# A change to a kernel

A Trainium2 kernel in raw Bass. Each change is traced through the code before it is run; then its result is given, and at the end why.

## The inputs

From the reference program:

~~~python
D_MODEL = 1024
BATCH = 1
SEQ = 512
DEPTH = 2
CHUNK = 64
LEFT_CHUNKS = 8
BAND = LEFT_CHUNKS + 1
N_HEADS = 16
HEAD_DIM = D_MODEL // N_HEADS
D_ATT = N_HEADS * HEAD_DIM
REL_CLIP = 128
N_REL = 2 * REL_CLIP + 1
D_RNN = ((4 * D_MODEL // 3 + 127) // 128) * 128
RNN_BLOCKS = 16
RNN_BLOCK_DIM = D_RNN // RNN_BLOCKS
CONV_WIDTH = 4
LRU_C = 8.0
D_FF = ((8 * D_MODEL // 3 + 127) // 128) * 128
EPS = 1e-6
IN_SPLITS = (D_RNN, 2 * D_RNN, 2 * D_RNN + D_ATT, 2 * D_RNN + 2 * D_ATT,
             2 * D_RNN + 3 * D_ATT, 2 * D_RNN + 3 * D_ATT + D_MODEL)
D_IN = 2 * D_RNN + 3 * D_ATT + 2 * D_MODEL
kernel_name = "hybrid_rglru_chunkattn_macaron"
_drawn_inputs = setup_inputs
def setup_inputs(seed: int = 0) -> dict:
    key = jax.random.key(seed)
    ks = jax.random.split(key, 32)
    nrm = lambda k, shape, scale: jax.random.normal(k, shape, jnp.float32) * scale
    gain = lambda k, shape: 1.0 + 0.02 * jax.random.normal(k, shape, jnp.float32)
    u = jax.random.uniform(ks[9], (DEPTH, D_RNN), jnp.float32, minval=0.9, maxval=0.999)
    a0 = u ** (1.0 / LRU_C)
    return {
        "x": nrm(ks[0], (BATCH, SEQ, D_MODEL), 1.0),
        "norm_ffn1": gain(ks[1], (DEPTH, D_MODEL)),
        "ffn1_w_gate": nrm(ks[2], (DEPTH, D_MODEL, D_FF), D_MODEL ** -0.5),
        "ffn1_w_up": nrm(ks[3], (DEPTH, D_MODEL, D_FF), D_MODEL ** -0.5),
        "ffn1_w_down": nrm(ks[4], (DEPTH, D_FF, D_MODEL), D_FF ** -0.5),
        "norm_mix": gain(ks[5], (DEPTH, D_MODEL)),
        "w_in": nrm(ks[6], (DEPTH, D_MODEL, D_IN), D_MODEL ** -0.5),
        "gate_bias": nrm(ks[7], (DEPTH, 2 * D_MODEL), 0.01),
        "conv_w": nrm(ks[8], (DEPTH, CONV_WIDTH, D_RNN), CONV_WIDTH ** -0.5),
        "conv_b": nrm(ks[10], (DEPTH, D_RNN), 0.01),
        "rg_w_a": nrm(ks[11], (DEPTH, RNN_BLOCKS, RNN_BLOCK_DIM, RNN_BLOCK_DIM), RNN_BLOCK_DIM ** -0.5),
        "rg_b_a": nrm(ks[12], (DEPTH, D_RNN), 0.01),
        "rg_w_x": nrm(ks[13], (DEPTH, RNN_BLOCKS, RNN_BLOCK_DIM, RNN_BLOCK_DIM), RNN_BLOCK_DIM ** -0.5),
        "rg_b_x": nrm(ks[14], (DEPTH, D_RNN), 0.01),
        "rg_lambda": jnp.log(a0) - jnp.log1p(-a0),
        "w_up_a": nrm(ks[15], (DEPTH, D_RNN, D_MODEL), D_RNN ** -0.5),
        "q_gain": gain(ks[16], (DEPTH, HEAD_DIM)),
        "k_gain": gain(ks[17], (DEPTH, HEAD_DIM)),
        "rel_table": nrm(ks[18], (DEPTH, N_HEADS, N_REL), 0.1),
        "w_up_b": nrm(ks[19], (DEPTH, D_ATT, D_MODEL), D_ATT ** -0.5),
        "w_out": nrm(ks[20], (DEPTH, D_MODEL, D_MODEL), D_MODEL ** -0.5),
        "norm_ffn2": gain(ks[21], (DEPTH, D_MODEL)),
        "ffn2_w_gate": nrm(ks[22], (DEPTH, D_MODEL, D_FF), D_MODEL ** -0.5),
        "ffn2_w_up": nrm(ks[23], (DEPTH, D_MODEL, D_FF), D_MODEL ** -0.5),
        "ffn2_w_down": nrm(ks[24], (DEPTH, D_FF, D_MODEL), D_FF ** -0.5),
    }
def setup_inputs(seed=0):
    import zlib
    import numpy as np
    out = dict(_drawn_inputs(seed))
    spreads = {}
    factors = {'norm_ffn1': 4.392,
     'norm_mix': 5.79,
     'gate_bias': 8.0,
     'rg_b_a': 23.293,
     'rg_b_x': 8.0,
     'q_gain': 8.0,
     'k_gain': 8.0,
     'rel_table': 7.362,
     'norm_ffn2': 4.984,
     'conv_b': 3.129}
    for name, (base, spread) in spreads.items():
        noise = np.random.default_rng([zlib.crc32(name.encode()), seed]).standard_normal(out[name].shape)
        drawn = base * np.exp(spread * noise) if base else spread * noise
        out[name] = __import__('jax').numpy.asarray(drawn.astype(out[name].dtype))
    for name, factor in factors.items():
        out[name] = (out[name] * factor).astype(out[name].dtype)
    return out
~~~

## The kernel

This version passes the check below. Parts that the changes do not touch are left out, as marked.

~~~python
from contextlib import ExitStack
import numpy as np
import concourse.bass as bass
from concourse import mybir
F32, F32R = mybir.dt.float32, mybir.dt.float32r
ACT, ALU = mybir.ActivationFunctionType, mybir.AluOpType
P = 128
D, S, DEPTH = 1024, 512, 2
HEADS, HD, CHUNK = 16, 64, 64
REL_CLIP, CONV, LRU_C, EPS = 128, 4, 8.0, 1e-6
RNN = ((4 * D // 3 + P - 1) // P) * P
RB = RNN // 16
FF = ((8 * D // 3 + P - 1) // P) * P
KD, KR, KF, KS = D // P, RNN // P, FF // P, S // P
PAIR = 2 * P
TURNS = FF // PAIR
SLOTS, AHEAD = 4, 3
CW = 4 * PAIR
XR0, YR0, Q0 = 0, RNN, 2 * RNN
K0, V0, G0 = Q0 + D, Q0 + 2 * D, Q0 + 3 * D
BANDS = [(m, g, k) for m in range(KR) for g in range(2) for k in (m - 1, m, m + 1) if 0 <= k < KR]
BPC = CW // P
RG_CHUNKS = -(-len(BANDS) // BPC)
G8 = [(0, 4), (4, 8)]
# ... lines 25 to 27 left out
UP_A = [G11A, G11A, G11B, G11B]
XR_CHUNKS = (KR // 2) * len(G8) + 1
FFN_CHUNKS = TURNS * 4 + (KD // 2) * len(G22)
MIX_CHUNKS = 2 * XR_CHUNKS + RG_CHUNKS + sum(map(len, UP_A)) + 2 * KD + 2 * KD + KD + KD + KD
CHUNKS = 2 * FFN_CHUNKS + MIX_CHUNKS
BEFORE_ATTENTION = FFN_CHUNKS + MIX_CHUNKS - 2 * KD
PAR, NPAR = {}, 0
for _name, _n in (("ffn1", KD), ("mix", KD), ("ffn2", KD), ("gate", 2 * KD), ("conv_w", CONV * KR), ("conv_b", KR),
                  ("b_a", KR), ("b_x", KR), ("lam", KR), ("q_gain", 1), ("k_gain", 1)):
    PAR[_name] = NPAR
    NPAR += _n
RELW = 2 * REL_CLIP + 1
RELPAD = 3 * P - 1
RELROW = 5 * P
TURNED = [(4, 0, KS * P, (0,)), (5, KS * P, KS * P, (1, 3)), (7, 2 * KS * P, 2 * P, (2,))]
HALF_LN2 = 0.5 * float(np.log(2.0))
TINY = 1e-37
PER_TURN = {"hi_made": 4, "lo_made": 4, "chunk_begun": 4, "for_act": 2, "for_dve": 2, "split_hi": 2, "split_lo": 2,
            **{f"bank_read{b}": 1 for b in range(4)}, **{f"raw_loaded{s}": 16 for s in range(SLOTS)}}
PER_LAYER = {
    "hi_made": CHUNKS, "lo_made": CHUNKS, "chunk_begun": CHUNKS, "for_act": 184, "for_dve": 148,
    "square_made": 3 * KD + 2 * KD, "square_used": 3 * KD + 2 * KD, "rstd_made": 3,
    "to_split": 3 * KD + KR + KD, "split_hi": 106, "split_lo": 98,
    "conv_begun": KR, "gated": KR, "tanh_made": KR, "logs_made": KR, "diff_made": KR, "drive_made": KR,
    "conv_step": 2 * KR, "scan_step": 2 * KR, "soft_step": 18, "lam_exp": 1, "decay_made": 1,
    "ga_used": KD, "qk_made": 2 * KD, "qk_rstd": 2 * KD, "band_masked": 1, "q_placed": HEADS + 2,
    "exp_made": HEADS * KS, "prob_made": HEADS * KS, "inv_made": HEADS,
    "bank_read0": 49, "bank_read1": 46, "bank_read2": 56, "bank_read3": 56, "bank_read4": 38, "bank_read5": 38,
    "bank_read6": 30, "bank_read7": 38,
    **{f"raw_loaded{s}": 16 * CHUNKS // SLOTS for s in range(SLOTS)},
    "band_loaded0": 16 * HEADS, "band_loaded1": 16 * HEADS, "par_loaded": 16}
class Count:
    def __init__(self, start):
        self.n, self.loops = start, {}
# ... lines 62 to 71 left out
    def step(self, sem, by=1):
        self.all[self.names[id(sem)]].n += by
    def made(self, sem, by=1):
        self.step(sem, by)
        return by
    def now(self, sem, back=0):
        self.step(sem, -back)
        v = self.all[self.names[id(sem)]].value()
        self.step(sem, back)
        return v
    def next(self, sem, by=1):
        self.step(sem, by)
        return self.now(sem)
    def enter(self, kind, table, reg, first=0):
        self.open[kind] = (table, first, {n: c.n for n, c in self.all.items()})
        for n, c in self.all.items():
            c.loops[kind] = (reg, table.get(n, 0))
            c.n -= first * table.get(n, 0)
    def leave(self, kind, passes):
        table, first, before = self.open.pop(kind)
        for n, c in self.all.items():
            per = table.get(n, 0)
            made = c.n + first * per - before[n]
            assert made in (0, per), (kind, n, made, per)
            c.n = before[n] + made * (passes - first)
            del c.loops[kind]
def trunk(nc, x_in, w_gate1, w_up1, w_down1, w_in, rg_band, w_up_a, w_up_b, w_out, w_gate2, w_up2, w_down2,
          params, rel_rev, out):
    rel_rows = nc.dram_tensor("rel_rows", (DEPTH * HEADS, RELROW), F32)
    rel_band = nc.dram_tensor("rel_band", (DEPTH * HEADS, P, S), F32)
    ctx = ExitStack()
    with ctx:
        def sb(name, shape, dt=F32):
            return ctx.enter_context(nc.sbuf_tensor(name, shape, dt))
        def sem(name):
            return ctx.enter_context(nc.semaphore(name))
        x = sb("x", [P, KD, S])
        h_hi, h_lo = sb("h_hi", [P, KD, S], F32R), sb("h_lo", [P, KD, S], F32R)
        raw = sb("raw", [P, SLOTS, CW])
        whi, wlo = sb("whi", [P, SLOTS, CW], F32R), sb("wlo", [P, SLOTS, CW], F32R)
        tmp = sb("tmp", [P, 2, S])
        square = sb("square", [P, 2, S])
        rstd = square[:, 0, :]
        ident, ones, ones_head = sb("ident", [P, P]), sb("ones", [P, P]), sb("ones_head", [P, P])
        par = sb("par", [P, NPAR])
        decay = sb("decay", [P, 2, KR])
        soft = sb("soft", [P, 4, KR])
        qg = sb("qg", [P, 1])
        carrier = sb("carrier", [1, HEADS * KS])
        mx, total, inv = sb("mx", [P, 2, KS]), sb("total", [P, 2, KS]), sb("inv", [P, 2, KS])
        def views(*parts):
            made = []
            with ExitStack() as scope:
                for n, (name, shape, dt) in enumerate(parts):
                    made.append(scope.enter_context(nc.sbuf_tensor(name, shape, dt)))
            return made
        R = KR * S
        act_hi, act_lo, gate, _ = views(("act_hi", [P, KF, S], F32R), ("act_lo", [P, KF, S], F32R),
                                        ("gate", [P, 2, S], F32), ("pad_f", [P, 2048], F32))
# ... lines 131 to 134 left out
        TRI = P * (KS * (KS + 1) // 2)
# ... lines 136 to 148 left out
        ps = ctx.enter_context(nc.psum_tensor("ps", [P, 8, S], F32))
        hi_made, lo_made, chunk_begun = sem("hi_made"), sem("lo_made"), sem("chunk_begun")
        raw_loaded = [sem(f"raw_loaded{s}") for s in range(SLOTS)]
        for_act, for_dve = sem("for_act"), sem("for_dve")
        bank_read = [sem(f"bank_read{b}") for b in range(8)]
        square_made, square_used, rstd_made = sem("square_made"), sem("square_used"), sem("rstd_made")
        to_split, split_hi, split_lo = sem("to_split"), sem("split_hi"), sem("split_lo")
        conv_begun, conv_step, gated, tanh_made = sem("conv_begun"), sem("conv_step"), sem("gated"), sem("tanh_made")
        logs_made, diff_made, drive_made = sem("logs_made"), sem("diff_made"), sem("drive_made")
# ... lines 158 to 161 left out
        band_loaded = [sem(f"band_loaded{n}") for n in range(2)]
        par_loaded = sem("par_loaded")
        counted = {
            "hi_made": hi_made, "lo_made": lo_made, "chunk_begun": chunk_begun, "for_act": for_act,
            "for_dve": for_dve, "square_made": square_made, "square_used": square_used, "rstd_made": rstd_made,
            "to_split": to_split, "split_hi": split_hi, "split_lo": split_lo, "conv_begun": conv_begun,
            "conv_step": conv_step, "gated": gated, "tanh_made": tanh_made, "logs_made": logs_made,
# ... lines 169 to 172 left out
            **{f"bank_read{b}": bank_read[b] for b in range(8)},
            **{f"raw_loaded{s}": raw_loaded[s] for s in range(SLOTS)},
            **{f"band_loaded{n}": band_loaded[n] for n in range(2)}}
        par_free = sem("par_free")
        x_loaded, rel_loaded, rel_padded, rel_stored, consts_made = (
            sem("x_loaded"), sem("rel_loaded"), sem("rel_padded"), sem("rel_stored"), sem("consts_made"))
        out_made, out_stored = sem("out_made"), sem("out_stored")
        STARTS = {"lo_made": SLOTS}
        def counts(**starts):
            return Counts(counted, {**STARTS, **starts})
        def mix_bank(n):
            return 2 + n % 6
        XR_T, RG_T, YR_T, UA_T, G_T, QK_T, V_T, UB_T, OUT_T = np.cumsum(
# ... lines 186 to 188 left out
        def _(sp):
            C = counts(lo_made=0)
# ... lines 191 to 198 left out
            def rows(w, kt):
                return w.rearrange("l (k p) n -> p (l k) n", p=P)
            def pairs(w, kt, l, col, n_pairs, groups):
                v_ = rows(w, kt)
                for j in range(n_pairs):
                    for a, b in (groups[j] if isinstance(groups[0], list) else groups):
                        load(v_[:, bass.ds(l * kt + a, b - a), col + j * PAIR:col + (j + 1) * PAIR], (b - a, PAIR))
            def ffn(w_gate, w_up, w_down, l):
                g_, u_ = rows(w_gate, KD), rows(w_up, KD)
                with sp.Fori(0, TURNS) as i:
                    C.enter("turn", PER_TURN, i)
                    for w in (g_, u_):
                        for a, b in G8:
                            load(w[:, bass.ds(l * KD + a, 4), bass.ds(i * PAIR, PAIR)], (4, PAIR))
                    C.leave("turn", TURNS)
                pairs(w_down, KF, l, 0, KD // 2, G22)
            sp.dma_start(x_tok[:, :, :], x_in.rearrange("b (t p) d -> p (b t) d", p=P)).then_inc(x_loaded, 16)
            sp.dma_start(rel_t[:, RELPAD:RELPAD + RELW], rel_rev).then_inc(rel_loaded, 16)
            with sp.Fori(0, DEPTH) as l:
                C.enter("layer", PER_LAYER, l)
                sp.wait_ge(par_free, l + 1)
                sp.dma_start(par[:, :].rearrange("p (a n) -> p a n", a=1),
                             params.rearrange("l p n -> p l n")[:, bass.ds(l, 1), :]).then_inc(par_loaded, 16)
                ffn(w_gate1, w_up1, w_down1, l)
                win = rows(w_in, KD)
# ... lines 224 to 262 left out
        def _(pool):
            C = counts()
# ... lines 265 to 307 left out
        def _(act):
            C = counts()
            place = [0]
            def ring(n=1):
                for _ in range(n):
                    s = place[0] % SLOTS
                    place[0] += 1
                    act.wait_ge(chunk_begun, C.next(chunk_begun))
                    act.wait_ge(raw_loaded[s], C.next(raw_loaded[s], 16))
                    nc.scalar.activation(whi[:, s, :], raw[:, s, :], ACT.Copy).then_inc(hi_made, C.made(hi_made))
            def col(name, j=0):
                return par[:, PAR[name] + j:PAR[name] + j + 1]
            def read(b, dst, func, **how):
                act.wait_ge(for_act, C.next(for_act))
                nc.scalar.activation(dst, ps[:, b, :], func, **how).then_inc(bank_read[b], C.made(bank_read[b]))
            def hi_of(dst, src):
                act.wait_ge(to_split, C.next(to_split))
                nc.scalar.activation(dst, src, ACT.Copy).then_inc(split_hi, C.made(split_hi))
            def squared(t, src):
                act.wait_ge(square_used, C.next(square_used))
                nc.scalar.activation(square[:, t % 2, :], src, ACT.Square).then_inc(square_made, C.made(square_made))
            def summed(ahead):
                C.step(square_used, ahead)
                act.wait_ge(square_used, C.now(square_used))
                C.step(square_used, -ahead)
            def norm():
                act.preload_act_table_set("natural_log_exp_and_others")
                summed(2)
                nc.scalar.activation(rstd, ps[:, 0, :], ACT.Ln, scale=1.0 / D, bias=EPS
                    ).then_inc(bank_read[0], C.made(bank_read[0]))
                act.wait_ge(bank_read[0], C.now(bank_read[0]))
                nc.scalar.activation(rstd, rstd, ACT.Exp, scale=-0.5).then_inc(rstd_made, C.made(rstd_made))
                for t in range(KD):
                    hi_of(h_hi[:, t, :], tmp[:, t % 2, :])
            def ffn():
                with act.Fori(0, TURNS) as i:
                    C.enter("turn", PER_TURN, i)
                    ring(2)
                    for m in range(2):
                        read(m, gate[:, m, :], ACT.Silu)
                    ring(2)
                    for m in range(2):
                        C.step(bank_read[2 + m])
                        act.wait_ge(bank_read[2 + m], C.now(bank_read[2 + m]))
                        nc.scalar.activation(
                            act_hi[:, :, :].rearrange("p k s -> p (k s)")[:, bass.ds((i * 2 + m) * S, S)],
                            tmp[:, m, :], ACT.Copy).then_inc(split_hi, C.made(split_hi))
                    C.leave("turn", TURNS)
                for j in range(KD // 2):
                    ring(len(G22))
                    for t in (2 * j, 2 * j + 1):
                        C.step(bank_read[4 + t % 4])
                        act.wait_ge(bank_read[4 + t % 4], C.now(bank_read[4 + t % 4]))
                        squared(t, x[:, t, :])
            act.wait_ge(rel_padded, 1)
            act.dma_start(rel_rows[:, :], rel_t[:, :]).then_inc(rel_stored, 16)
            act.wait_ge(rel_stored, 16)
            act.dma_start(rel_band[:, :, :], bass.AP(rel_rows, P - 1, [[RELROW, DEPTH * HEADS], [-1, P], [1, S]])
                          ).then_inc(rel_stored, 16)
            for t in range(KD):
                C.step(bank_read[t])
                act.wait_ge(bank_read[t], C.now(bank_read[t]))
                squared(t, x[:, t, :])
            ring(AHEAD)
            with act.Fori(0, DEPTH) as l:
                C.enter("layer", PER_LAYER, l)
                C.step(par_loaded, 16)
                norm()
                C.step(soft_step, 2)
                act.wait_ge(soft_step, C.now(soft_step))
                nc.scalar.activation(soft[:, 1, :], soft[:, 1, :], ACT.Exp, scale=-1.0
                    ).then_inc(lam_exp, C.made(lam_exp))
                C.step(soft_step, 16)
                ffn()
                norm()
                def conv_init(t):
                    act.wait_ge(for_act, C.next(for_act))
                    nc.scalar.activation(
                        u[:, t, :], ps[:, mix_bank(XR_T + t), :], ACT.Identity,
                        scale=col("conv_w", (CONV - 1) * KR + t), bias=col("conv_b", t)
                            ).then_inc(conv_begun, C.made(conv_begun))
                    C.step(bank_read[mix_bank(XR_T + t)])
# ... lines 390 to 517 left out
                for t in range(KD):
                    if t % 2 == 0:
                        ring(2)
                    C.step(bank_read[mix_bank(OUT_T + t)])
                    act.wait_ge(bank_read[mix_bank(OUT_T + t)], C.now(bank_read[mix_bank(OUT_T + t)]))
                    squared(t, x[:, t, :])
                norm()
                ffn()
                C.leave("layer", DEPTH)
            for t in range(KS):
                act.wait_ge(for_act, C.next(for_act))
                nc.scalar.activation(y_tok[:, t, 0:S], ps[:, 2 * t, :], ACT.Copy).then_inc(out_made, 1)
        @block.vector
        def _(dve):
            C = counts(square_used=2)
            def col(name, j=0):
                return par[:, PAR[name] + j:PAR[name] + j + 1]
            def lo_of(dst, src, hi):
                dve.wait_ge(split_hi, C.next(split_hi))
                nc.vector.tensor_tensor(dst, src, hi.bitcast(F32), ALU.subtract).then_inc(split_lo, C.made(split_lo))
            def added(t):
                dve.wait_ge(square_made, C.next(square_made, 2 if t == 1 else 1))
                if t > 1:
                    dve.wait_ge(square_used, C.now(square_used))
                nc.vector.tensor_tensor(square[:, t % 2, :], square[:, t % 2, :], square[:, (t + 1) % 2, :],
                                        ALU.add).then_inc(square_used, C.made(square_used))
            def squares_behind(t):
                if 2 <= t < KD - 1:
                    added(t - 1)
                if t == KD - 2:
                    added(t)
                if t == KD - 1:
                    C.step(square_made)
                    C.step(square_used, 2)
            def norm(name):
                C.step(bank_read[0])
                dve.wait_ge(rstd_made, C.next(rstd_made))
                def scaled(t):
                    nc.vector.scalar_tensor_tensor(
                        tmp[:, t % 2, :], x[:, t, :], col(name, t), rstd, ALU.mult, ALU.mult
                            ).then_inc(to_split, C.made(to_split))
                scaled(0)
                scaled(1)
                for t in range(KD):
                    lo_of(h_lo[:, t, :], tmp[:, t % 2, :], h_hi[:, t, :])
                    if t + 2 < KD:
                        dve.wait_ge(split_lo, C.now(split_lo))
                        scaled(t + 2)
            def ffn():
                with dve.Fori(0, TURNS) as i:
                    C.enter("turn", PER_TURN, i)
                    for m in range(2):
                        C.step(bank_read[m])
                        dve.wait_ge(bank_read[m], C.now(bank_read[m]))
                        dve.wait_ge(split_lo, C.now(split_lo, 1 - m))
                        dve.wait_ge(for_dve, C.next(for_dve))
                        nc.vector.tensor_tensor(tmp[:, m, :], ps[:, 2 + m, :], gate[:, m, :],
                                                                     ALU.mult
                            ).then_inc(bank_read[2 + m], C.made(bank_read[2 + m]))
                    for m in range(2):
                        at = bass.ds((i * 2 + m) * S, S)
                        lo_of(act_lo[:, :, :].rearrange("p k s -> p (k s)")[:, at], tmp[:, m, :],
                              act_hi[:, :, :].rearrange("p k s -> p (k s)")[:, at])
                    C.leave("turn", TURNS)
                for t in range(KD):
                    dve.wait_ge(for_dve, C.next(for_dve))
                    nc.vector.scalar_tensor_tensor(
                        x[:, t, :], ps[:, 4 + t % 4, :], 0.5, x[:, t, :], ALU.mult, ALU.add
                            ).then_inc(bank_read[4 + t % 4], C.made(bank_read[4 + t % 4]))
                    squares_behind(t)
            dve.wait_ge(rel_loaded, 16)
            nc.vector.tensor_copy(rel_t[:, 0:RELPAD],
                                  rel_t[:, RELPAD:RELPAD + 1].to_broadcast([DEPTH * HEADS, RELPAD])
                                  ).then_inc(rel_padded, 1)
            for t in range(KD):
                dve.wait_ge(for_dve, C.next(for_dve))
                nc.vector.tensor_copy(x[:, t, :], ps[:, t, :]).then_inc(bank_read[t], C.made(bank_read[t]))
                squares_behind(t)
            with dve.Fori(0, DEPTH) as l:
                C.enter("layer", PER_LAYER, l)
                dve.wait_ge(par_loaded, C.next(par_loaded, 16))
                lam = par[:, PAR["lam"]:PAR["lam"] + KR]
                neg, z, c, e = (soft[:, n, :] for n in range(4))
                nc.vector.tensor_scalar(neg, lam, -1.0, None, ALU.mult).then_inc(soft_step, C.made(soft_step))
                dve.wait_ge(soft_step, C.now(soft_step))
                nc.vector.tensor_tensor(z, neg, lam, ALU.max).then_inc(soft_step, C.made(soft_step))
                norm("ffn1")
                dve.wait_ge(lam_exp, C.next(lam_exp))
                nc.vector.tensor_scalar(c, z, 2.0, None, ALU.add).then_inc(soft_step, C.made(soft_step))
                dve.wait_ge(soft_step, C.now(soft_step))
                nc.vector.reciprocal(c, c).then_inc(soft_step, C.made(soft_step))
# ... lines 609 to 628 left out
                dve.wait_ge(soft_step, C.now(soft_step))
                nc.vector.tensor_scalar(qg[:, :], col("q_gain"), HD ** -0.5, None, ALU.mult
                    ).then_inc(decay_made, C.made(decay_made))
                ffn()
                norm("mix")
                def conv(t):
                    b = mix_bank(XR_T + t)
                    dve.wait_ge(conv_begun, C.next(conv_begun))
# ... lines 637 to 770 left out
                for t in range(KD):
                    b = mix_bank(OUT_T + t)
                    dve.wait_ge(for_dve, C.next(for_dve))
                    nc.vector.tensor_tensor(x[:, t, :], ps[:, b, :], x[:, t, :], ALU.add
                                            ).then_inc(bank_read[b], C.made(bank_read[b]))
                    squares_behind(t)
                norm("ffn2")
                nc.vector.memset(soft[:, 0, :], 0.0).then_inc(par_free, 1)
                ffn()
                C.leave("layer", DEPTH)
            for t in range(KS):
                dve.wait_ge(for_dve, C.next(for_dve))
                nc.vector.tensor_copy(y_tok[:, t, S:D], ps[:, 2 * t + 1, :]).then_inc(out_made, 1)
        @block.tensor
        def _(pe):
            C = counts()
            place = [0]
            begun = [True]
            def chunk():
                s = place[0] % SLOTS
                place[0] += 1
                pe.wait_ge(lo_made, C.next(lo_made))
                begun[0] = False
                return s
            def product(b, w_hi, w_lo, x_hi, x_lo, start, stop):
                ins = pe.matmul(ps[:, b, :], w_hi, x_lo, start=start, stop=False)
                if not begun[0]:
                    ins.then_inc(chunk_begun, C.made(chunk_begun))
                    begun[0] = True
                pe.matmul(ps[:, b, :], w_hi, x_hi, start=False, stop=False)
                return pe.matmul(ps[:, b, :], w_lo, x_hi, start=False, stop=stop)
            def columns(s, at, m):
                return whi[:, s, at + m * P:at + (m + 1) * P], wlo[:, s, at + m * P:at + (m + 1) * P]
            def pair(groups, kt, banks, hi, lo, ready, wait):
                for g, (a, z) in enumerate(groups):
                    s = chunk()
                    for m, b in enumerate(banks):
                        if g == 0:
                            pe.wait_ge(bank_read[b], C.now(bank_read[b]))
                        for kk in range(a, z):
                            if wait and m == 0:
                                pe.wait_ge(split_lo, C.next(split_lo))
                            ins = product(b, *columns(s, (kk - a) * PAIR, m), hi[:, kk, :], lo[:, kk, :],
                                          kk == 0, kk == kt - 1)
                        if g == len(groups) - 1:
                            ins.then_inc(ready, C.made(ready))
                            C.step(bank_read[b])
            def single(b, hi, lo, ready):
                s = chunk()
                pe.wait_ge(bank_read[b], C.now(bank_read[b]))
                for kk in range(KD):
                    ins = product(b, *columns(s, kk * P, 0), hi[:, kk, :], lo[:, kk, :], kk == 0, kk == KD - 1)
                ins.then_inc(ready, C.made(ready))
                C.step(bank_read[b])
            def summed():
                pe.wait_ge(square_made, C.next(square_made, KD))
                pe.wait_ge(bank_read[0], C.now(bank_read[0]))
                for n in range(2):
                    pe.matmul(ps[:, 0, :], ones[:, :], square[:, n, :], start=n == 0, stop=n == 1
                              ).then_inc(square_used, 1)
                C.step(bank_read[0])
            def ffn():
                def turn(wait):
                    for w in range(2):
                        pair(G8, KD, (2 * w, 2 * w + 1), h_hi, h_lo, for_dve if w else for_act,
                             wait and w == 0)
                turn(True)
                with pe.Fori(1, TURNS) as i:
                    C.enter("turn", PER_TURN, i, 1)
                    turn(False)
                    C.leave("turn", TURNS)
                for j in range(KD // 2):
                    pair(G22, KF, (4 + 2 * (j % 2), 5 + 2 * (j % 2)), act_hi, act_lo, for_dve, j == 0)
                summed()
            pe.wait_ge(consts_made, 5)
            pe.wait_ge(x_loaded, 16)
            for t in range(KD):
                for n in range(KS):
                    ins = pe.transpose(ps[:, t, n * P:(n + 1) * P], x_tok[:, n, t * P:(t + 1) * P], ident[:, :])
                ins.then_inc(for_dve, C.made(for_dve))
                C.step(bank_read[t])
            summed()
            with pe.Fori(0, DEPTH) as l:
                C.enter("layer", PER_LAYER, l)
                ffn()
                for t in range(0, KR - 1, 2):
                    pair(G8, KD, (mix_bank(XR_T + t), mix_bank(XR_T + t + 1)), h_hi, h_lo, for_act, t == 0)
                single(mix_bank(XR_T + KR - 1), h_hi, h_lo, for_act)
                seen = 0
# ... lines 860 to 958 left out
                    pair(G8, KD, (mix_bank(UB_T + t), mix_bank(UB_T + t + 1)), h_hi, h_lo, for_dve, False)
                for t in range(0, KD, 2):
                    pair(G8, KD, (mix_bank(OUT_T + t), mix_bank(OUT_T + t + 1)), m_hi, m_lo, for_dve, t == 0)
                summed()
                ffn()
                C.leave("layer", DEPTH)
            for b in range(1, 8):
# ... lines 966 to 972 left out
def tri(i):
    return P * (i * (i + 1) // 2)
def kernel(**inputs):
    import concourse.bacc as bacc
    from concourse.bass_utils import run_bass_kernel_spmd as run
    a = {n: np.ascontiguousarray(v) for n, v in inputs.items()}
    def tiles(v):
        return v.reshape(DEPTH, -1, P).transpose(0, 2, 1)
    conv = a["conv_w"].reshape(DEPTH, CONV * RNN)
    params = np.concatenate(
        [tiles(a[n]) for n in ("norm_ffn1", "norm_mix", "norm_ffn2", "gate_bias")] + [tiles(conv)]
        + [tiles(a[n]) for n in ("conv_b", "rg_b_a", "rg_b_x", "rg_lambda")]
        + [np.concatenate([a[n], a[n]], axis=1)[:, :, None] for n in ("q_gain", "k_gain")], axis=2)
    band = np.zeros((DEPTH, P, len(BANDS) * P), np.float32)
# ... lines 987 to 994 left out
    rel = a["rel_table"][:, :, ::-1].reshape(DEPTH * HEADS, RELW)
    arrays = {
        "x": a["x"], "w_gate1": a["ffn1_w_gate"], "w_up1": a["ffn1_w_up"], "w_down1": a["ffn1_w_down"],
        "w_in": a["w_in"], "rg_band": band, "w_up_a": a["w_up_a"], "w_up_b": a["w_up_b"], "w_out": a["w_out"],
        "w_gate2": a["ffn2_w_gate"], "w_up2": a["ffn2_w_up"], "w_down2": a["ffn2_w_down"], "params": params,
        "rel_rev": rel,
    }
    arrays = {f"in_{n}": np.ascontiguousarray(v) for n, v in arrays.items()}
    nc = bacc.Bacc("TRN2", target_bir_lowering=False, num_devices=1)
    args = [nc.dram_tensor(n, v.shape, mybir.dt.from_np(v.dtype), kind="ExternalInput").ap()
            for n, v in arrays.items()]
    args.append(nc.dram_tensor("out", (1, S, D), F32, kind="ExternalOutput").ap())
# ... lines 1007 to 1009 left out
~~~

## The check

Each version is built for the chip and then run in the instruction-level simulator with its race detector on. The run must end, and the outputs must be finite and agree with the reference within bounds. A version can fail by a data race, a semaphore race, a deadlock, NaN or inf, wrong values, a read of memory that it has not written, or a refusal by the build. The simulator fills memory that was never written with NaN and refuses most reads of bytes that still belong to an earlier tile.

## Change 1, to the kernel above

~~~diff
--- before.py
+++ after.py
@@ -32,7 +32,7 @@
 CHUNKS = 2 * FFN_CHUNKS + MIX_CHUNKS
 BEFORE_ATTENTION = FFN_CHUNKS + MIX_CHUNKS - 2 * KD
 PAR, NPAR = {}, 0
-for _name, _n in (("ffn1", KD), ("mix", KD), ("ffn2", KD), ("gate", 2 * KD), ("conv_w", CONV * KR), ("conv_b", KR),
+for _name, _n in (("ffn1_next", KD), ("mix", KD), ("ffn2", KD), ("gate", 2 * KD), ("conv_w", CONV * KR), ("conv_b", KR),
                   ("b_a", KR), ("b_x", KR), ("lam", KR), ("q_gain", 1), ("k_gain", 1)):
     PAR[_name] = NPAR
     NPAR += _n
@@ -42,17 +42,18 @@
 TURNED = [(4, 0, KS * P, (0,)), (5, KS * P, KS * P, (1, 3)), (7, 2 * KS * P, 2 * P, (2,))]
 HALF_LN2 = 0.5 * float(np.log(2.0))
 TINY = 1e-37
-PER_TURN = {"hi_made": 4, "lo_made": 4, "chunk_begun": 4, "for_act": 2, "for_dve": 2, "split_hi": 2, "split_lo": 2,
+PER_TURN = {"hi_made": 4, "lo_made": 4, "chunk_begun": 4, "for_dve": 4, "silu_made": 2, "to_split": 2,
+            "split_hi": 2, "split_lo": 2,
             **{f"bank_read{b}": 1 for b in range(4)}, **{f"raw_loaded{s}": 16 for s in range(SLOTS)}}
 PER_LAYER = {
-    "hi_made": CHUNKS, "lo_made": CHUNKS, "chunk_begun": CHUNKS, "for_act": 184, "for_dve": 148,
+    "hi_made": CHUNKS, "lo_made": CHUNKS, "chunk_begun": CHUNKS, "for_act": 140, "for_dve": 192, "silu_made": 4 * TURNS,
     "square_made": 3 * KD + 2 * KD, "square_used": 3 * KD + 2 * KD, "rstd_made": 3,
-    "to_split": 3 * KD + KR + KD, "split_hi": 106, "split_lo": 98,
+    "to_split": 3 * KD + 4 * TURNS + KR + KD, "split_hi": 106, "split_lo": 98,
     "conv_begun": KR, "gated": KR, "tanh_made": KR, "logs_made": KR, "diff_made": KR, "drive_made": KR,
     "conv_step": 2 * KR, "scan_step": 2 * KR, "soft_step": 18, "lam_exp": 1, "decay_made": 1,
     "ga_used": KD, "qk_made": 2 * KD, "qk_rstd": 2 * KD, "band_masked": 1, "q_placed": HEADS + 2,
     "exp_made": HEADS * KS, "prob_made": HEADS * KS, "inv_made": HEADS,
-    "bank_read0": 49, "bank_read1": 46, "bank_read2": 56, "bank_read3": 56, "bank_read4": 38, "bank_read5": 38,
+    "bank_read0": 47, "bank_read1": 46, "bank_read2": 56, "bank_read3": 56, "bank_read4": 40, "bank_read5": 38,
     "bank_read6": 30, "bank_read7": 38,
     **{f"raw_loaded{s}": 16 * CHUNKS // SLOTS for s in range(SLOTS)},
     "band_loaded0": 16 * HEADS, "band_loaded1": 16 * HEADS, "par_loaded": 16}
@@ -96,7 +97,7 @@
             c.n = before[n] + made * (passes - first)
             del c.loops[kind]
 def trunk(nc, x_in, w_gate1, w_up1, w_down1, w_in, rg_band, w_up_a, w_up_b, w_out, w_gate2, w_up2, w_down2,
-          params, rel_rev, out):
+          params, rel_rev, first_gain, out):
     rel_rows = nc.dram_tensor("rel_rows", (DEPTH * HEADS, RELROW), F32)
     rel_band = nc.dram_tensor("rel_band", (DEPTH * HEADS, P, S), F32)
     ctx = ExitStack()
@@ -112,6 +113,7 @@
         tmp = sb("tmp", [P, 2, S])
         square = sb("square", [P, 2, S])
         rstd = square[:, 0, :]
+        next_gain = sb("next_gain", [P, KD])
         ident, ones, ones_head = sb("ident", [P, P]), sb("ones", [P, P]), sb("ones_head", [P, P])
         par = sb("par", [P, NPAR])
         decay = sb("decay", [P, 2, KR])
@@ -151,6 +153,7 @@
         raw_loaded = [sem(f"raw_loaded{s}") for s in range(SLOTS)]
         for_act, for_dve = sem("for_act"), sem("for_dve")
         bank_read = [sem(f"bank_read{b}") for b in range(8)]
+        silu_made = sem("silu_made")
         square_made, square_used, rstd_made = sem("square_made"), sem("square_used"), sem("rstd_made")
         to_split, split_hi, split_lo = sem("to_split"), sem("split_hi"), sem("split_lo")
         conv_begun, conv_step, gated, tanh_made = sem("conv_begun"), sem("conv_step"), sem("gated"), sem("tanh_made")
@@ -162,7 +165,7 @@
         band_loaded = [sem(f"band_loaded{n}") for n in range(2)]
         par_loaded = sem("par_loaded")
         counted = {
-            "hi_made": hi_made, "lo_made": lo_made, "chunk_begun": chunk_begun, "for_act": for_act,
+            "hi_made": hi_made, "lo_made": lo_made, "chunk_begun": chunk_begun, "for_act": for_act, "silu_made": silu_made,
             "for_dve": for_dve, "square_made": square_made, "square_used": square_used, "rstd_made": rstd_made,
             "to_split": to_split, "split_hi": split_hi, "split_lo": split_lo, "conv_begun": conv_begun,
             "conv_step": conv_step, "gated": gated, "tanh_made": tanh_made, "logs_made": logs_made,
@@ -173,7 +176,7 @@
             **{f"bank_read{b}": bank_read[b] for b in range(8)},
             **{f"raw_loaded{s}": raw_loaded[s] for s in range(SLOTS)},
             **{f"band_loaded{n}": band_loaded[n] for n in range(2)}}
-        par_free = sem("par_free")
+        par_free, gain_loaded = sem("par_free"), sem("gain_loaded")
         x_loaded, rel_loaded, rel_padded, rel_stored, consts_made = (
             sem("x_loaded"), sem("rel_loaded"), sem("rel_padded"), sem("rel_stored"), sem("consts_made"))
         out_made, out_stored = sem("out_made"), sem("out_stored")
@@ -213,6 +216,7 @@
                     C.leave("turn", TURNS)
                 pairs(w_down, KF, l, 0, KD // 2, G22)
             sp.dma_start(x_tok[:, :, :], x_in.rearrange("b (t p) d -> p (b t) d", p=P)).then_inc(x_loaded, 16)
+            sp.dma_start(next_gain[:, :], first_gain).then_inc(gain_loaded, 16)
             sp.dma_start(rel_t[:, RELPAD:RELPAD + RELW], rel_rev).then_inc(rel_loaded, 16)
             with sp.Fori(0, DEPTH) as l:
                 C.enter("layer", PER_LAYER, l)
@@ -330,56 +334,60 @@
                 C.step(square_used, ahead)
                 act.wait_ge(square_used, C.now(square_used))
                 C.step(square_used, -ahead)
-            def norm():
+            def rstd_from(b):
                 act.preload_act_table_set("natural_log_exp_and_others")
                 summed(2)
-                nc.scalar.activation(rstd, ps[:, 0, :], ACT.Ln, scale=1.0 / D, bias=EPS
-                    ).then_inc(bank_read[0], C.made(bank_read[0]))
-                act.wait_ge(bank_read[0], C.now(bank_read[0]))
+                nc.scalar.activation(rstd, ps[:, b, :], ACT.Ln, scale=1.0 / D, bias=EPS
+                                     ).then_inc(bank_read[b], C.made(bank_read[b]))
+                act.wait_ge(bank_read[b], C.now(bank_read[b]))
                 nc.scalar.activation(rstd, rstd, ACT.Exp, scale=-0.5).then_inc(rstd_made, C.made(rstd_made))
-                for t in range(KD):
+            def renewed(t, b, to_ffn):
+                C.step(bank_read[b])
+                if to_ffn:
                     hi_of(h_hi[:, t, :], tmp[:, t % 2, :])
-            def ffn():
+                else:
+                    act.wait_ge(bank_read[b], C.now(bank_read[b]))
+                squared(t, x[:, t, :])
+            def ffn(to_ffn):
                 with act.Fori(0, TURNS) as i:
                     C.enter("turn", PER_TURN, i)
                     ring(2)
                     for m in range(2):
-                        read(m, gate[:, m, :], ACT.Silu)
+                        C.step(bank_read[m])
+                        act.wait_ge(bank_read[m], C.now(bank_read[m]))
+                        nc.scalar.activation(gate[:, m, :], gate[:, m, :], ACT.Silu
+                                             ).then_inc(silu_made, C.made(silu_made))
                     ring(2)
                     for m in range(2):
                         C.step(bank_read[2 + m])
-                        act.wait_ge(bank_read[2 + m], C.now(bank_read[2 + m]))
-                        nc.scalar.activation(
-                            act_hi[:, :, :].rearrange("p k s -> p (k s)")[:, bass.ds((i * 2 + m) * S, S)],
-                            tmp[:, m, :], ACT.Copy).then_inc(split_hi, C.made(split_hi))
+                        hi_of(act_hi[:, :, :].rearrange("p k s -> p (k s)")[:, bass.ds((i * 2 + m) * S, S)],
+                              tmp[:, m, :])
                     C.leave("turn", TURNS)
                 for j in range(KD // 2):
                     ring(len(G22))
                     for t in (2 * j, 2 * j + 1):
-                        C.step(bank_read[4 + t % 4])
-                        act.wait_ge(bank_read[4 + t % 4], C.now(bank_read[4 + t % 4]))
-                        squared(t, x[:, t, :])
+                        renewed(t, 4 + t % 4, to_ffn)
             act.wait_ge(rel_padded, 1)
             act.dma_start(rel_rows[:, :], rel_t[:, :]).then_inc(rel_stored, 16)
             act.wait_ge(rel_stored, 16)
+            ring(AHEAD)
+            for t in range(KD):
+                renewed(t, t, True)
             act.dma_start(rel_band[:, :, :], bass.AP(rel_rows, P - 1, [[RELROW, DEPTH * HEADS], [-1, P], [1, S]])
                           ).then_inc(rel_stored, 16)
-            for t in range(KD):
-                C.step(bank_read[t])
-                act.wait_ge(bank_read[t], C.now(bank_read[t]))
-                squared(t, x[:, t, :])
-            ring(AHEAD)
             with act.Fori(0, DEPTH) as l:
                 C.enter("layer", PER_LAYER, l)
                 C.step(par_loaded, 16)
-                norm()
+                rstd_from(4)
                 C.step(soft_step, 2)
                 act.wait_ge(soft_step, C.now(soft_step))
                 nc.scalar.activation(soft[:, 1, :], soft[:, 1, :], ACT.Exp, scale=-1.0
                     ).then_inc(lam_exp, C.made(lam_exp))
                 C.step(soft_step, 16)
-                ffn()
-                norm()
+                ffn(False)
+                rstd_from(0)
+                for t in range(KD):
+                    hi_of(h_hi[:, t, :], tmp[:, t % 2, :])
                 def conv_init(t):
                     act.wait_ge(for_act, C.next(for_act))
                     nc.scalar.activation(
@@ -518,11 +526,9 @@
                 for t in range(KD):
                     if t % 2 == 0:
                         ring(2)
-                    C.step(bank_read[mix_bank(OUT_T + t)])
-                    act.wait_ge(bank_read[mix_bank(OUT_T + t)], C.now(bank_read[mix_bank(OUT_T + t)]))
-                    squared(t, x[:, t, :])
-                norm()
-                ffn()
+                    renewed(t, mix_bank(OUT_T + t), True)
+                rstd_from(4)
+                ffn(True)
                 C.leave("layer", DEPTH)
             for t in range(KS):
                 act.wait_ge(for_act, C.next(for_act))
@@ -549,6 +555,19 @@
                 if t == KD - 1:
                     C.step(square_made)
                     C.step(square_used, 2)
+            def renewed(t, gain, first=False):
+                if t >= 2 or not first:
+                    dve.wait_ge(split_lo, C.now(split_lo))
+                nc.vector.tensor_scalar(tmp[:, t % 2, :], x[:, t, :], gain, None, ALU.mult
+                                        ).then_inc(to_split, C.made(to_split))
+                if t >= 1:
+                    lo_of(h_lo[:, t - 1, :], tmp[:, (t - 1) % 2, :], h_hi[:, t - 1, :])
+                if t >= 2:
+                    added(t - 1)
+                if t == KD - 1:
+                    lo_of(h_lo[:, t, :], tmp[:, t % 2, :], h_hi[:, t, :])
+                    C.step(square_made)
+                    C.step(square_used, 2)
             def norm(name):
                 C.step(bank_read[0])
                 dve.wait_ge(rstd_made, C.next(rstd_made))
@@ -563,17 +582,23 @@
                     if t + 2 < KD:
                         dve.wait_ge(split_lo, C.now(split_lo))
                         scaled(t + 2)
-            def ffn():
+            def ffn(to_ffn):
                 with dve.Fori(0, TURNS) as i:
                     C.enter("turn", PER_TURN, i)
                     for m in range(2):
-                        C.step(bank_read[m])
-                        dve.wait_ge(bank_read[m], C.now(bank_read[m]))
+                        dve.wait_ge(for_dve, C.next(for_dve))
+                        nc.vector.tensor_tensor(gate[:, m, :], ps[:, m, :], rstd, ALU.mult
+                                                ).then_inc(bank_read[m], C.made(bank_read[m]))
+                    for m in range(2):
                         dve.wait_ge(split_lo, C.now(split_lo, 1 - m))
                         dve.wait_ge(for_dve, C.next(for_dve))
-                        nc.vector.tensor_tensor(tmp[:, m, :], ps[:, 2 + m, :], gate[:, m, :],
-                                                                     ALU.mult
-                            ).then_inc(bank_read[2 + m], C.made(bank_read[2 + m]))
+                        nc.vector.tensor_tensor(tmp[:, m, :], ps[:, 2 + m, :], rstd, ALU.mult
+                                                ).then_inc(bank_read[2 + m], C.made(bank_read[2 + m]))
+                    for m in range(2):
+                        dve.wait_ge(silu_made, C.next(silu_made))
+                        dve.wait_ge(bank_read[2 + m], C.now(bank_read[2 + m]))
+                        nc.vector.tensor_tensor(tmp[:, m, :], tmp[:, m, :], gate[:, m, :], ALU.mult
+                                                ).then_inc(to_split, C.made(to_split))
                     for m in range(2):
                         at = bass.ds((i * 2 + m) * S, S)
                         lo_of(act_lo[:, :, :].rearrange("p k s -> p (k s)")[:, at], tmp[:, m, :],
@@ -583,16 +608,22 @@
                     dve.wait_ge(for_dve, C.next(for_dve))
                     nc.vector.scalar_tensor_tensor(
                         x[:, t, :], ps[:, 4 + t % 4, :], 0.5, x[:, t, :], ALU.mult, ALU.add
-                            ).then_inc(bank_read[4 + t % 4], C.made(bank_read[4 + t % 4]))
-                    squares_behind(t)
+                        ).then_inc(bank_read[4 + t % 4], C.made(bank_read[4 + t % 4]))
+                    if to_ffn:
+                        dve.wait_ge(bank_read[4 + t % 4], C.now(bank_read[4 + t % 4]))
+                        renewed(t, next_gain[:, t:t + 1])
+                    else:
+                        squares_behind(t)
             dve.wait_ge(rel_loaded, 16)
             nc.vector.tensor_copy(rel_t[:, 0:RELPAD],
                                   rel_t[:, RELPAD:RELPAD + 1].to_broadcast([DEPTH * HEADS, RELPAD])
                                   ).then_inc(rel_padded, 1)
+            dve.wait_ge(gain_loaded, 16)
             for t in range(KD):
                 dve.wait_ge(for_dve, C.next(for_dve))
                 nc.vector.tensor_copy(x[:, t, :], ps[:, t, :]).then_inc(bank_read[t], C.made(bank_read[t]))
-                squares_behind(t)
+                dve.wait_ge(bank_read[t], C.now(bank_read[t]))
+                renewed(t, next_gain[:, t:t + 1], True)
             with dve.Fori(0, DEPTH) as l:
                 C.enter("layer", PER_LAYER, l)
                 dve.wait_ge(par_loaded, C.next(par_loaded, 16))
@@ -601,7 +632,8 @@
                 nc.vector.tensor_scalar(neg, lam, -1.0, None, ALU.mult).then_inc(soft_step, C.made(soft_step))
                 dve.wait_ge(soft_step, C.now(soft_step))
                 nc.vector.tensor_tensor(z, neg, lam, ALU.max).then_inc(soft_step, C.made(soft_step))
-                norm("ffn1")
+                C.step(bank_read[4])
+                dve.wait_ge(rstd_made, C.next(rstd_made))
                 dve.wait_ge(lam_exp, C.next(lam_exp))
                 nc.vector.tensor_scalar(c, z, 2.0, None, ALU.add).then_inc(soft_step, C.made(soft_step))
                 dve.wait_ge(soft_step, C.now(soft_step))
@@ -629,7 +661,7 @@
                 dve.wait_ge(soft_step, C.now(soft_step))
                 nc.vector.tensor_scalar(qg[:, :], col("q_gain"), HD ** -0.5, None, ALU.mult
                     ).then_inc(decay_made, C.made(decay_made))
-                ffn()
+                ffn(False)
                 norm("mix")
                 def conv(t):
                     b = mix_bank(XR_T + t)
@@ -773,10 +805,13 @@
                     dve.wait_ge(for_dve, C.next(for_dve))
                     nc.vector.tensor_tensor(x[:, t, :], ps[:, b, :], x[:, t, :], ALU.add
                                             ).then_inc(bank_read[b], C.made(bank_read[b]))
-                    squares_behind(t)
-                norm("ffn2")
-                nc.vector.memset(soft[:, 0, :], 0.0).then_inc(par_free, 1)
-                ffn()
+                    dve.wait_ge(bank_read[b], C.now(bank_read[b]))
+                    renewed(t, col("ffn2", t))
+                C.step(bank_read[4])
+                dve.wait_ge(rstd_made, C.next(rstd_made))
+                nc.vector.tensor_copy(next_gain[:, :], par[:, PAR["ffn1_next"]:PAR["ffn1_next"] + KD]
+                                      ).then_inc(par_free, 1)
+                ffn(True)
                 C.leave("layer", DEPTH)
             for t in range(KS):
                 dve.wait_ge(for_dve, C.next(for_dve))
@@ -801,7 +836,7 @@
                 return pe.matmul(ps[:, b, :], w_lo, x_hi, start=False, stop=stop)
             def columns(s, at, m):
                 return whi[:, s, at + m * P:at + (m + 1) * P], wlo[:, s, at + m * P:at + (m + 1) * P]
-            def pair(groups, kt, banks, hi, lo, ready, wait):
+            def pair(groups, kt, banks, hi, lo, ready, wait, behind=None):
                 for g, (a, z) in enumerate(groups):
                     s = chunk()
                     for m, b in enumerate(banks):
@@ -815,6 +850,8 @@
                         if g == len(groups) - 1:
                             ins.then_inc(ready, C.made(ready))
                             C.step(bank_read[b])
+                    if behind:
+                        behind(g)
             def single(b, hi, lo, ready):
                 s = chunk()
                 pe.wait_ge(bank_read[b], C.now(bank_read[b]))
@@ -822,26 +859,23 @@
                     ins = product(b, *columns(s, kk * P, 0), hi[:, kk, :], lo[:, kk, :], kk == 0, kk == KD - 1)
                 ins.then_inc(ready, C.made(ready))
                 C.step(bank_read[b])
-            def summed():
+            def summed(b):
                 pe.wait_ge(square_made, C.next(square_made, KD))
-                pe.wait_ge(bank_read[0], C.now(bank_read[0]))
+                pe.wait_ge(bank_read[b], C.now(bank_read[b]))
                 for n in range(2):
-                    pe.matmul(ps[:, 0, :], ones[:, :], square[:, n, :], start=n == 0, stop=n == 1
+                    pe.matmul(ps[:, b, :], ones[:, :], square[:, n, :], start=n == 0, stop=n == 1
                               ).then_inc(square_used, 1)
-                C.step(bank_read[0])
+                C.step(bank_read[b])
             def ffn():
-                def turn(wait):
-                    for w in range(2):
-                        pair(G8, KD, (2 * w, 2 * w + 1), h_hi, h_lo, for_dve if w else for_act,
-                             wait and w == 0)
-                turn(True)
+                pair(G8, KD, (0, 1), h_hi, h_lo, for_dve, True, lambda g: g == 0 and summed(4))
+                pair(G8, KD, (2, 3), h_hi, h_lo, for_dve, False)
                 with pe.Fori(1, TURNS) as i:
                     C.enter("turn", PER_TURN, i, 1)
-                    turn(False)
+                    pair(G8, KD, (0, 1), h_hi, h_lo, for_dve, False)
+                    pair(G8, KD, (2, 3), h_hi, h_lo, for_dve, False)
                     C.leave("turn", TURNS)
                 for j in range(KD // 2):
                     pair(G22, KF, (4 + 2 * (j % 2), 5 + 2 * (j % 2)), act_hi, act_lo, for_dve, j == 0)
-                summed()
             pe.wait_ge(consts_made, 5)
             pe.wait_ge(x_loaded, 16)
             for t in range(KD):
@@ -849,10 +883,10 @@
                     ins = pe.transpose(ps[:, t, n * P:(n + 1) * P], x_tok[:, n, t * P:(t + 1) * P], ident[:, :])
                 ins.then_inc(for_dve, C.made(for_dve))
                 C.step(bank_read[t])
-            summed()
             with pe.Fori(0, DEPTH) as l:
                 C.enter("layer", PER_LAYER, l)
                 ffn()
+                summed(0)
                 for t in range(0, KR - 1, 2):
                     pair(G8, KD, (mix_bank(XR_T + t), mix_bank(XR_T + t + 1)), h_hi, h_lo, for_act, t == 0)
                 single(mix_bank(XR_T + KR - 1), h_hi, h_lo, for_act)
@@ -959,7 +993,6 @@
                     pair(G8, KD, (mix_bank(UB_T + t), mix_bank(UB_T + t + 1)), h_hi, h_lo, for_dve, False)
                 for t in range(0, KD, 2):
                     pair(G8, KD, (mix_bank(OUT_T + t), mix_bank(OUT_T + t + 1)), m_hi, m_lo, for_dve, t == 0)
-                summed()
                 ffn()
                 C.leave("layer", DEPTH)
             for b in range(1, 8):
@@ -980,7 +1013,7 @@
         return v.reshape(DEPTH, -1, P).transpose(0, 2, 1)
     conv = a["conv_w"].reshape(DEPTH, CONV * RNN)
     params = np.concatenate(
-        [tiles(a[n]) for n in ("norm_ffn1", "norm_mix", "norm_ffn2", "gate_bias")] + [tiles(conv)]
+        [tiles(a_) for a_ in (np.roll(a["norm_ffn1"], -1, axis=0), a["norm_mix"], a["norm_ffn2"], a["gate_bias"])] + [tiles(conv)]
         + [tiles(a[n]) for n in ("conv_b", "rg_b_a", "rg_b_x", "rg_lambda")]
         + [np.concatenate([a[n], a[n]], axis=1)[:, :, None] for n in ("q_gain", "k_gain")], axis=2)
     band = np.zeros((DEPTH, P, len(BANDS) * P), np.float32)
@@ -997,7 +1030,7 @@
         "x": a["x"], "w_gate1": a["ffn1_w_gate"], "w_up1": a["ffn1_w_up"], "w_down1": a["ffn1_w_down"],
         "w_in": a["w_in"], "rg_band": band, "w_up_a": a["w_up_a"], "w_up_b": a["w_up_b"], "w_out": a["w_out"],
         "w_gate2": a["ffn2_w_gate"], "w_up2": a["ffn2_w_up"], "w_down2": a["ffn2_w_down"], "params": params,
-        "rel_rev": rel,
+        "rel_rev": rel, "first_gain": tiles(a["norm_ffn1"])[0],
     }
     arrays = {f"in_{n}": np.ascontiguousarray(v) for n, v in arrays.items()}
     nc = bacc.Bacc("TRN2", target_bir_lowering=False, num_devices=1)
~~~

### Trace

1. Hunks in order.
 - `PAR`: `ffn1` becomes `ffn1_next`, same width.
 - `PER_TURN`, `PER_LAYER`: new counts for `for_act`, `for_dve`, `silu_made`, `to_split`, `bank_read0` and `bank_read4`.
 - `trunk`: argument `first_gain`, buffer `next_gain` [P, 8], semaphores `silu_made` and `gain_loaded`.
 - SP: one more load.
 - ACT: `norm` becomes `rstd_from(b)`; `renewed` added; SiLU runs in place on `gate`; `hi_of` makes `act_hi`; `ring(AHEAD)` moves ahead of the first squares and the `rel_band` DMA behind them.
 - DVE: `renewed`; three multiplies per tile in the turn; `norm("ffn1")` and `norm("ffn2")` go; `next_gain` copy increments `par_free`.
 - PE: `summed(b)`, with bank 4 filled inside the first `pair`.
 - Host: rolled gain and `first_gain`.

2. Arithmetic. Column scaling by `rstd` commutes with the product over D, since the `ones` matmul gives every partition the same row over S. So (W·(x·gain))·rstd equals the old value. SiLU is applied after the `rstd` multiply, and the up branch gets `rstd` too. Layer 0 uses `first_gain`; `np.roll(..., -1, axis=0)` puts layer 1's gain in layer 0's `par`. The last copy is layer 0's gain and feeds an unused h. `tiles(...)[0]` is [128, 8], matching `next_gain`; the dict order matches the argument order.

3. Turn counts. PE makes 4 `for_dve` a turn and DVE takes 2+2. ACT makes 2 `silu_made`, DVE takes 2. DVE makes 2 `to_split`, ACT takes 2 through `hi_of`. Two FFNs of 11 turns move 44 counts: `for_act` 184-44=140, `for_dve` 148+44=192, `silu_made` 44. Two sums per layer go from bank 0 to bank 4: 49-2=47, 38+2=40. All agree.

4. Does moving h ahead by one FFN break `split_lo`? DVE makes 8 in the prologue, and 98 per layer still (the end-of-layer 8 replaces the first norm's 8). PE in layer 0 waits 1..8, then through 30 for the 22 act tiles; layer 1 starts at 98 and waits 99..106, and DVE has made 8+98=106 by then. It balances; PE waits for none of the extra 8 at the end.

5. Square chain. `renewed` calls `added(t-1)` for t=2..7, giving six adds, `added(1)` to `added(6)`, as `squares_behind` did. ACT's `squared(t)` for t=2 needs `square_used` 3, which is the first add over DVE's start of 2. `squared(7)` needs 8, supplied by `added(6)` at t=7. `rstd_from` needs 10: 2+6 plus PE's two. At t=7, DVE does `added(6)` before `lo_of(7)`, while ACT does `squared(6)`, `hi_of(7)`, `squared(7)`; no circle. The starting 2 is in unprinted lines, unchanged in number.

6. `tmp` in `renewed`: at t=2 `tmp[:, 0]` was read by ACT's `hi_of(0)` and DVE's `lo_of(0)`; the wait `split_lo` at its current count covers that `lo_of`, which itself waited `split_hi`. At t=0 in the prologue nothing used `tmp`; elsewhere the wait is made. In the turn, `C.now(split_lo, 1 - m)` covers the previous reader of the same half, including h tiles 6 and 7 on turn 0. The second multiply waits `silu_made` and `bank_read[2 + m]`, so its read of `tmp` is ordered.

7. `gate`: DVE writes it, ACT waits `bank_read[m]`, rewrites in place, increments `silu_made`, DVE waits. The next turn's DVE write follows that wait, and it follows its own read through `lo_of`'s wait on `split_hi`, which ACT increments after waiting for that multiply's `to_split`. PE refills bank 0 only after `bank_read[0]`, which DVE's multiply now increments.

8. Is `rstd` (`square[:, 0, :]`) overwritten while turns still read it? The next writer is ACT's `squared(0)` in the down part. With `to_ffn` false it waits the x update on DVE; with true, `hi_of` waits `to_split` issued after that update. Both lie behind DVE's last `rstd` read on a queue the Trainium skill's PSUM page calls strict FIFO. Closed.

9. Can the sum inside the first pair deadlock? PE takes one chunk, then waits for eight squares. ACT has converted three chunks ahead, so that chunk does not need ACT's next `ring`. The squares need DVE's `renewed`, whose `for_dve` came from earlier PE work, and ACT's own `ring` calls ahead of them. ACT then sits in `rstd_from(4)` until the two matmuls finish. Afterwards g=1 uses the second ready chunk. In the prologue, `ring(AHEAD)` now precedes the squares; it needs `chunk_begun`, raw loads and SP's `par_free` of 1, none of which printed ACT or PE work supplies before the layer, so the move creates no printed dependence.

10. Bank 4 against the open groups in banks 0 and 1: the PSUM page makes `first_mm` clear only its own bank, so the partial gate sums survive. PE waits `bank_read[4]`, covering transposes, OUT or down reads. ACT's `Ln` increments it once; DVE mirrors with `C.step(bank_read[4])` in both places.

11. h is rewritten during OUT and down. In the down part PE's gate/up reads of h precede `for_dve`. In OUT PE reads `m_hi` and `m_lo`; `h_hi` is a permanent buffer, and the allocation of `m_hi` is not printed, so aliasing is not asserted. x is rewritten by DVE only after down matmuls, behind PE's wait on all squares.

12. `next_gain`: SP's load is waited through `gain_loaded` before the first use. The copy follows `renewed(t, col("ffn2", t))` on DVE, and `par_free` fires on its completion, so SP cannot reload `par` under it. The reads come after many later DVE self-waits (`split_lo`, `bank_read`), so the scalar is not stale. Operands are fp32 SBUF [P, 1].

13. Tail: PE waits from bank 1 on, and the rest is unprinted. Bank 0's last reader is the last turn's DVE multiply, which precedes the `act_lo` tiles PE awaits in the down product. Banks 4 to 7 cover the final x.

14. Space: permanent buffers add to 109,172 bytes and the FFN views to 102,400, so 211,572 against about 208 KiB; 32 more gives 211,604. Other views are unprinted, but the growth is 32 bytes.

15. No fault is found. The riskiest new access is `squared(0)` writing over `rstd`, closed by the `to_split` or `bank_read` wait; next is h written during OUT, resting on separate buffers. A pass is forecast.

Verdict before the run: it passes the check (chance of passing: 85 in 100).

### Result

The version passed the check.

## Why change 1 passed

A near version deadlocked:

~~~text
DeadlockException: Deadlock detected!
simulate(): machine quiescent with 8 timeline(s) still parked — deadlock:
  Core 0: ACT waits for SP, SP waits for DVE, DVE waits for ACT.
  The program has branches, so an instruction said to be still to come may never run.
  Core 0: ACT is stuck at I-4235 (Activation, kernel.py:321): raw_loaded0 (Sem103) is 944 and must be >= 960. SP I-92 (DMACopy, kernel.py:201) adds 16 on each pass of its loop, and SP is stuck in that loop at I-12081; 39 more instructions would add to it.
[cut]
~~~

From that version to this one (the hunks that bear on the fault; 5 others are left out):

~~~diff
--- before.py
+++ after.py
@@ -610,9 +610,9 @@
                         x[:, t, :], ps[:, 4 + t % 4, :], 0.5, x[:, t, :], ALU.mult, ALU.add
                         ).then_inc(bank_read[4 + t % 4], C.made(bank_read[4 + t % 4]))
-                    if gain is None:
+                    if to_ffn:
+                        dve.wait_ge(bank_read[4 + t % 4], C.now(bank_read[4 + t % 4]))
+                        renewed(t, next_gain[:, t:t + 1])
+                    else:
                         squares_behind(t)
-                    else:
-                        dve.wait_ge(bank_read[4 + t % 4], C.now(bank_read[4 + t % 4]))
-                        renewed(t, col(gain, t))
             dve.wait_ge(rel_loaded, 16)
             nc.vector.tensor_copy(rel_t[:, 0:RELPAD],
@@ -810,7 +810,7 @@
                 C.step(bank_read[4])
                 dve.wait_ge(rstd_made, C.next(rstd_made))
-                nc.vector.memset(carrier[0:1, 0:1], 0.0)
-                ffn("ffn1_next")
-                nc.vector.memset(soft[:, 0, :], 0.0).then_inc(par_free, 1)
+                nc.vector.tensor_copy(next_gain[:, :], par[:, PAR["ffn1_next"]:PAR["ffn1_next"] + KD]
+                                      ).then_inc(par_free, 1)
+                ffn(True)
                 C.leave("layer", DEPTH)
             for t in range(KS):
~~~

The easiest place to break is the release of `par`. ACT runs `ring(AHEAD)`, three chunks ahead, so the last `ring(len(G22))` of layer 0 asks for layer 1 chunks. SP loads those only after `sp.wait_ge(par_free, l + 1)`.

DVE must therefore release `par` without needing ACT to pass that ring. Here DVE copies `par[:, PAR["ffn1_next"]:PAR["ffn1_next"] + KD]` to `next_gain`, and that copy carries `.then_inc(par_free, 1)` ahead of `ffn(True)`. The down part then reads `next_gain`, so a reload of `par` cannot harm it. The kernel before the change also released ahead of `ffn()`.

The near version read `col(gain, t)` from `par` in the down part, so it released only after `ffn("ffn1_next")`. In that ffn DVE's `lo_of` needs `split_hi` from ACT's `hi_of`, which stands behind the ring. The message shows the circle: ACT waits for SP with `raw_loaded0` at 944 of 960, SP waits for DVE, DVE waits for ACT. The part of it shown prints only ACT's semaphore; `par_free` and `split_hi` for the other two are likely.

The rule comes from the code: a release that gates prefetched loads must precede work depending on them.

On a chip. No chip run of this version is shown, and a pass in the simulator leaves that open.

The trace in hindsight. The forecast was right, but the deciding circle was never traced. Step 12 came nearest: it placed `par_free` on the copy and used it only against a reload under the read. Step 9 tested deadlock at the sum and in the prologue, not at the layer's end, where ACT's ring needs layer 1 loads.

Step 11 is false: "x is rewritten by DVE only after down matmuls"; the OUT loop also writes `x[:, t, :]` with `ALU.add`, and the prologue copies into it. Step 6 is inexact where it names only t=0 of the prologue and says that elsewhere the wait is made: `if t >= 2 or not first` skips it at t=1 of the prologue too, harmlessly, since `tmp[:, 1, :]` has no earlier user there.

The counts of steps 3 to 5 and the bytes of step 14 recount correctly. Steps 5 and 9 leaned on unprinted starting counts, 11 and 13 on unprinted views and tail; the pass settles these for the simulator.

To carry over. When a per-layer parameter buffer's release gates a loader whose chunks another engine prefetches across the layer boundary, check that the release comes before any work that waits on what that engine does behind its prefetch of the next layer's chunks, and copy out any value needed later.
